# A change to a kernel

A Trainium2 kernel in raw Bass. Each change is traced through the code before it is run; then its result is given, and at the end why.

## The inputs

From the reference program:

~~~python
D_MODEL = 1024
BATCH = 1
SEQ = 512
DEPTH = 1
N_META = 16
BLOCK = 128
PAD = BLOCK - N_META
CHUNK = 64
HG_HEADS = D_MODEL // 128
HG_DK = 128
HG_DV = 128
HG_KDIM = HG_HEADS * HG_DK
HG_WIDTH = HG_HEADS * HG_DV
DA_HEADS = D_MODEL // 128
DA_D = 64
DA_WIDTH = DA_HEADS * 2 * DA_D
ROPE_DIM = DA_D // 4
ROPE_THETA = 500000.0
EPS = 1e-6
PROJ_SIZES = (HG_KDIM, HG_KDIM, HG_WIDTH, HG_WIDTH,
              DA_WIDTH, DA_WIDTH, DA_WIDTH, DA_WIDTH, D_MODEL, D_MODEL)
PROJ_WIDTH = sum(PROJ_SIZES)
kernel_name = "hgrn2_diffattn_gated_hybrid"
_drawn_inputs = setup_inputs
def setup_inputs(seed: int = 0) -> dict:
    key = jax.random.key(seed)
    ks = jax.random.split(key, 14)
    f32 = jnp.float32
    nrm = lambda k, shape, s: jax.random.normal(k, shape, f32) * s
    return {
        "x": nrm(ks[0], (BATCH, SEQ, D_MODEL), 1.0),
        "meta_tokens": nrm(ks[1], (N_META, D_MODEL), 1.0),
        "norm_g": 1.0 + nrm(ks[2], (DEPTH, D_MODEL), 0.02),
        "w_in": nrm(ks[3], (DEPTH, D_MODEL, PROJ_WIDTH), D_MODEL ** -0.5),
        "hg_lb_logits": nrm(ks[4], (DEPTH + 1, HG_KDIM), 0.5),
        "hg_norm_g": 1.0 + nrm(ks[5], (DEPTH, HG_DV), 0.02),
        "da_lambda": nrm(ks[6], (DEPTH, 4, DA_D), 0.1),
        "da_norm_g": 1.0 + nrm(ks[7], (DEPTH, 2 * DA_D), 0.02),
        "w_branch_a": nrm(ks[8], (DEPTH, HG_WIDTH, D_MODEL), HG_WIDTH ** -0.5),
        "w_branch_b": nrm(ks[9], (DEPTH, DA_WIDTH, D_MODEL), DA_WIDTH ** -0.5),
        "w_out": nrm(ks[10], (DEPTH, D_MODEL, D_MODEL), D_MODEL ** -0.5),
        "final_g": 1.0 + nrm(ks[11], (D_MODEL,), 0.02),
    }
def setup_inputs(seed=0):
    import zlib
    import numpy as np
    out = dict(_drawn_inputs(seed))
    spreads = {}
    factors = {'norm_g': 3.44, 'hg_norm_g': 8.0, 'da_norm_g': 8.0, 'final_g': 2.827}
    for name, (base, spread) in spreads.items():
        noise = np.random.default_rng([zlib.crc32(name.encode()), seed]).standard_normal(out[name].shape)
        drawn = base * np.exp(spread * noise) if base else spread * noise
        out[name] = __import__('jax').numpy.asarray(drawn.astype(out[name].dtype))
    for name, factor in factors.items():
        out[name] = (out[name] * factor).astype(out[name].dtype)
    return out
~~~

## The kernel

This version passes the check below. Parts that the changes do not touch are left out, as marked.

~~~python
from dataclasses import dataclass
import numpy as np
import concourse.bass as bass
from concourse import mybir
F32 = mybir.dt.float32
F32R = mybir.dt.float32r
BF16 = mybir.dt.bfloat16
U8 = mybir.dt.uint8
ALU = mybir.AluOpType
ACT = mybir.ActivationFunctionType
AX = mybir.AxisListType
P = 128
D = 1024
SEQ = 512
META = 16
TOK = META + SEQ
KT = D // P
HEADS = D // P
CH = SEQ // P
NT = CH + 1
EPS = 1e-6
LAM_INIT = 0.2
DA_D = 64
SCALE = DA_D ** -0.5
ROPE_DIM = DA_D // 4
ROPE_THETA = 500000.0
NEG = -1e30
HUGE = 3e38
LEVELS = [1 << i for i in range(7)]
SCRATCH = 4096
X_ORDER = (0, 1, CH, 2, 3)
HQ, HF, HI, HZ, AQ, AK, AV, AZ, GA, GB = (i * D for i in range(10))
UNIT = 1024
BLK = 512
SLOTS = 7
UNIT_SLOTS = 4
SLOT_OF = (0, 2, 3, 1)
SETS = 2
UNITS = 4
PARTS = 7
PAIRS = ((HI, HZ), (AV, AZ), (HF, HQ), (AK, AQ))
PAIRS_A_HEAD = len(PAIRS)
PART_ORDER = (0, 1, 4, 5, 3, 6, 2)
T_ORDER = (1, 5, 2, 4)
BY_VECTOR = (0, 1, 5, 6)
BY_DMA = (3, 2, 4)
FIRST = 2 * UNITS
UNITS_END = FIRST + 2 * UNITS
GATES = KT - 2
HEAD_PAIRS = PAIRS_A_HEAD * HEADS - 2
ALL_PAIRS = HEAD_PAIRS + GATES
B0 = UNITS_END + PARTS * ALL_PAIRS + 1
OPENED = 2 * UNITS
LOWS_OPENED = UNITS + 1
ORDER = [(d, 0) for d in range(4)] + [(d, 1) for d in range(4)] + [(d, j) for d in range(4, KT) for j in range(2)]
BRANCH_UNITS = len(ORDER)
# ... lines 57 to 62 stand in the diff
AT_STEPS = ["s0", "s1", "values", "t0", "s2", "a0", "t1", "a1", "t2", "s3", "a2", "t3", "a3", "turn"]
HG, AT = len(HG_STEPS), len(AT_STEPS)
FIRST_HG_AT = dict(zip(HG_STEPS, (2, 6, 10, 14, 17, 20, 23, 27, 29, 31, 35, 51)))
FIRST_AT_AT = dict(zip(AT_STEPS, (16, 16, 28, 31, 32, 34, 34, 36, 37, 40, 43, 48, 50, 57)))
HG_AT = dict(zip(HG_STEPS, (2, 7, 11, 14, 18, 22, 25, 28, 30, 33, 35, 52)))
AT_AT = dict(zip(AT_STEPS, (27, 27, 28, 33, 33, 35, 35, 37, 37, 39, 42, 46, 48, 55)))
@dataclass(frozen=True)
class Pair:
    q: object
    set: int
    loads: object
    gate: int = 0
    fours: object = 0
    adds: object = 0
def pair_of(h, p):
    q, loads = PAIRS_A_HEAD * h - 2 + p, 2 * h + 2 + p // 2
    if p % PAIRS_A_HEAD == PAIRS_A_HEAD - 1:
        return Pair(q, p % 2, loads, 0, h + 1 + p // PAIRS_A_HEAD)
    return Pair(q, p % 2, loads, 0, 0, (PAIRS_A_HEAD - 1) * h + p - 1)
def gate_pair(n):
    return Pair(HEAD_PAIRS + n, n % 2, 2 * HEADS + 2 + n // 2, n, HEADS + n + 1)
def constants():
    ident = np.eye(P, dtype=np.float32)
    q, k = np.arange(P)[:, None], np.arange(P)[None, :]
    bias = np.zeros((P, SEQ), np.float32)
    bias[:, SEQ - P:] = np.where(k <= q, np.float32(0), np.float32(NEG))
    masks = np.zeros((P, len(LEVELS), 2, 2, P // 2), np.uint8)
    s = np.arange(P)[:, None]
    j = np.arange(P // 2)[None, :]
    for i, m in enumerate(LEVELS):
        for back in range(2):
            t = (j // m) * 2 * m + m * (1 - back) + j % m
            masks[:, i, back, :, :] = ((s // (2 * m) == t // (2 * m)) & ((s // m) % 2 == back))[:, None, :]
    half = ROPE_DIM // 2
    inv = np.float32(ROPE_THETA) ** (-np.arange(half, dtype=np.float32) * np.float32(2.0) / np.float32(ROPE_DIM))
    ang = np.arange(TOK, dtype=np.float32)[None, :] * inv.astype(np.float32)[:, None]
    cos, sin = np.cos(ang), np.sin(ang)
    rope = np.zeros((P, 2, TOK), np.float32)
# ... lines 101 to 105 left out
def build(nc, x, meta_tokens, norm_g, w_in, lb_logits, hg_norm_g, da_lambda, da_norm_g,
# ... lines 107 to 120 left out
    w_hi, o = at("w_hi", [P, UNIT_SLOTS, UNIT], F32R, o)
    w_lo, o = at("w_lo", [P, UNIT_SLOTS, UNIT], F32R, o)
    region_o = o
    x_in, o2 = at("x_in", [P, NT, D], F32, region_o)
    g_in, o2 = at("g_in", [P, D], F32, o2)
    x_sq, o2 = at("x_sq", [P, D], F32, o2)
# ... lines 127 to 131 left out
    y_out, o3 = at("y_out", [P, CH, D], F32, region_o)
    y_sq, o3 = at("y_sq", [P, SEQ], F32, o3)
# ... lines 134 to 175 left out
    g_fin, o2 = at("g_fin", [P, D], F32, region_h)
# ... lines 177 to 181 left out
    m_hi, o2 = at("m_hi", [P, KT, SEQ], F32R, base)
    m_lo, o2 = at("m_lo", [P, KT, SEQ], F32R, o2)
    ob_hi, o2 = at("ob_hi", [P, KT, SEQ], F32R, base + 33792)
    x_res, o2 = at("x_res", [P, CH, D], F32, o2)
# ... lines 186 to 192 left out
    ss, ms, rstd, half_neg, ss2 = (cols(NT) for _ in range(5))
    nb, l_1, l_2, e_l = (cols(CH) for _ in range(4))
    nb_meta, r_2, c_2 = cols(2), cols(1), cols(1)
    ps = nc.alloc_psum_tensor("ps", [P, 8, 512], F32)
    def bank(i):
        return ps[:, i, :]
# ... lines 199 to 207 left out
    left_stored, right_stored = sem("left_stored"), sem("right_stored")
# ... lines 209 to 247 left out
    o_done, o_taken, o_sq, o_half, o_gained, o_ms, o_rstd, y_left, y_right = (sem(n) for n in (
        "o_done", "o_taken", "o_sq", "o_half", "o_gained", "o_ms", "o_rstd", "y_left", "y_right"))
# ... lines 250 to 274 left out
    def unit_hi(act, r, loads, slot, free, negate=False):
# ... lines 276 to 278 left out
        act.activation(w_hi[:, slot, :], raw_at(r), ACT.Copy).then_inc(hi_ready, 1)
        if negate:
            act.activation(w_lo[:, slot, :], raw_at(r), ACT.Copy, scale=-1.0).then_inc(unit_neg, 1)
    def unit_lo(eng, n, r, slot, ready):
        eng.wait_ge(hi_ready, n)
        eng.tensor_tensor(w_lo[:, slot, :], raw_at(r), w_hi[:, slot, :].bitcast(F32), ALU.subtract).then_inc(ready, 1)
    def part_hi(act, pr, *js):
        for j in js:
# ... lines 287 to 299 left out
            act.activation(part_at(w_hi, j), part_src(pr, j), ACT.Copy).then_inc(pair_hi[j], 1)
            if by_dma(pr, j):
                act.activation(part_at(w_lo, j), part_src(pr, j), ACT.Copy, scale=-1.0).then_inc(part_neg[j], 1)
    def part_lo(dve, pr, *js):
        for j in js:
            dve.wait_ge(pair_hi[j], pr.q + 1)
            dve.tensor_tensor(part_at(w_lo, j), part_src(pr, j), part_at(w_hi, j).bitcast(F32), ALU.subtract) \
                .then_inc(pair_lo[j], 1)
    def sum_2(dve, pr):
# ... lines 309 to 312 left out
        dve.tensor_tensor(a_11, w_sum[:, pr.set, :], a_11, ALU.add).then_inc(sum2_made, 1)
    def sum_4(dve, pr):
# ... lines 315 to 317 left out
        dve.tensor_tensor(a_1[:, BLK:], a_1[:, 0:BLK], a_1[:, BLK:], ALU.add).then_inc(sum4_made, 1)
    def walk(t, at_e, *dims):
        return bass.AP(t.tensor, t.offset + at_e, [list(t.ap[0])] + [list(d) for d in dims])
    HALF = SEQ // 2
# ... lines 322 to 342 left out
    with block:
        @block.sync
        def _(sp):
# ... lines 346 to 379 left out
            for i in range(CH):
                sp.dma_start(x_in[:, i, :], x[i * P:(i + 1) * P, :]).then_inc(x_loaded[i], 16)
                if i == 0:
                    sp.dma_start(g_in[:, :], norm_g.to_broadcast([P, D])).then_inc(norm_in, 16)
# ... lines 384 to 401 left out
            columns(0, HZ, 1)
            sp.wait_ge(lo_ready, 3)
            columns(0, AV, 2)
            sp.wait_ge(lo_ready, 4)
            columns(0, AZ, 3)
            sp.wait_ge(lo_ready, LOWS_OPENED)
            sp.wait_ge(unit_added[0], 16)
            sp.sem_inc(slot_free, 1)
            load_set(pair_of(0, 2), 1, PAIRS[2])
            sp.wait_ge(unit_added[1], 16)
            sp.wait_ge(unit_added[2], 16)
            sp.sem_inc(slot_free, 1)
            load_set(pair_of(0, 3), 1, PAIRS[3])
            with sp.Fori(0, HEADS - 2) as i:
                loads_of_head(i + 1, False)
            loads_of_head(HEADS - 1, True)
            for n in range(GATES):
                before = gate_pair(n - 2) if n >= 2 else pair_of(HEADS - 1, n + 2)
                load_pair(gate_pair(n), before, n + 2, (GA, GB))
            sp.dma_start(g_fin[:, :], final_g.rearrange("(a n) -> a n", a=1).to_broadcast([P, D])) \
                .then_inc(xres_loaded, 16)
            for u, (d, j) in enumerate(ORDER):
                if u < 4:
                    before = gate_pair(GATES - 2 + u // 2)
                    sp.wait_ge(pair_lo[6], before.q + 1)
                    if u % 2 == 1:
                        sp.wait_ge(*low_done(before, 2))
                        sp.wait_ge(*low_done(before, 4))
                else:
                    sp.wait_ge(lo_ready, LOWS_OPENED + u - 3)
                load(u % 4, (w_branch_a, w_branch_b)[j][d:d + 1, :, :])
            for half in range(2):
                for c in range(4):
                    u = BRANCH_UNITS + 4 * half + c
                    sp.wait_ge(lo_ready, LOWS_OPENED + u - 3)
                    load(u % 4, w_out[4 * half + c:4 * half + c + 1, :, :])
                if half == 0:
                    for i in range(CH):
# ... lines 440 to 446 stand in the diff
        def _(pool):
            pool.memset(half_neg, -0.5).then_inc(g_pre, 1)
            for tail in (pT[:, CH, :], v_b[:, CH, :], v_a[:, CH, :], k_tok[:, CH - 1, :]):
                pool.memset(tail, 0.0).then_inc(g_pre, 1)
            pool.wait_ge(g_pre, 1)
            for n, i in enumerate(X_ORDER):
                m = P if i < CH else META
                pool.wait_ge(x_ms, n + 1)
                pool.tensor_tensor(rstd[0:m, i:i + 1], ms[0:m, i:i + 1], half_neg[0:m, 0:1], ALU.pow) \
                    .then_inc(x_rstd, 1)
            def add_unit(n, r, slot):
                pool.wait_ge(unit_neg, n + 1)
                pool.sem_inc(adds_begun, 1)
                pool.dma_start(w_lo[:, slot, :], raw_at(r), accum_op=ALU.add).then_inc(unit_added[n], 16)
            def add_s3(pr):
                r = 2 * pr.set
                pool.wait_ge(w_loaded[r], 16 * pr.loads)
                pool.wait_ge(w_loaded[r + 1], 16 * pr.loads)
                pool.sem_inc(adds_begun, 1)
                pool.dma_start(raw_at(r + 1)[:, 0:BLK], raw_at(r)[:, 0:BLK], accum_op=ALU.add) \
                    .then_inc(s3_added[pr.set], 16)
            def add_s1(pr):
                pool.wait_ge(base_loaded[pr.set], sets_done(pr))
                pool.wait_ge(late_loaded[pr.set], sets_done(pr))
                pool.sem_inc(adds_begun, 1)
                pool.dma_start(w_sum[:, pr.set, :], raw_at(2 * pr.set + 1)[:, BLK:], accum_op=ALU.add) \
                    .then_inc(s1_added[pr.set], 16)
            def add_part(pr, j):
                pool.wait_ge(part_neg[j], pr.adds if j == 4 else pr.q + 1)
                pool.sem_inc(adds_begun, 1)
                pool.dma_start(part_at(w_lo, j), part_src(pr, j), accum_op=ALU.add).then_inc(part_added[j], 16)
            def rstd_pow(n):
                pool.wait_ge(ms_ready, n)
                pool.tensor_tensor(rstd[:, 0:CH], ms[:, 0:CH], half_neg[:, 0:CH], ALU.pow).then_inc(rstd_ready, 1)
            def head(h):
                p_0, p_1_, p_2, p_3 = (pair_of(h, p) for p in range(PAIRS_A_HEAD))
                for pr, after, ahead in ((p_0, p_1_, p_2), (p_1_, p_2, p_3)):
                    add_part(pr, 4)
# ... lines 485 to 524 left out
            for t in range(CH):
                pool.wait_ge(o_ms, t + 1)
                pool.tensor_tensor(rstd[:, t:t + 1], ms[:, t:t + 1], half_neg[:, 0:1], ALU.pow).then_inc(o_rstd, 1)
        @block.tensor
        def _(pe):
            def three(dst, w, rhs, start, stop):
                pe.matmul(dst, w[0], rhs[0], start=start, stop=False, skip_group_check=True)
                pe.matmul(dst, w[0], rhs[1], start=False, stop=False, skip_group_check=True)
                return pe.matmul(dst, w[1], rhs[0], start=False, stop=stop, skip_group_check=True)
# ... lines 534 to 559 left out
            def recurrent_in(s, b, k):
                if b:
                    return tuple(backwards(a, k) for a in (uT_hi, uT_lo))
                return tuple(a[:, k, META if s == 1 else 0:META + HALF] for a in (uT_hi, uT_lo))
            def section(s, slot, ks):
                for k in ks:
                    w = tuple(a[:, slot, k * P:(k + 1) * P] for a in (w_hi, w_lo))
                    if s in (0, 1, 4):
                        for b in range(2):
                            last = three(recurrent_out(s, b), w, recurrent_in(s, b, k), k == 0 and (s, b) != (1, 1),
                                         k == KT - 1)
                    elif s % 2 == 0:
                        for b in range(2):
                            rhs = tuple(a[:, k, b * (TOK // 2):(b + 1) * (TOK // 2)] for a in (uT_hi, uT_lo))
                            last = three(PAIR[:, b, :], w, rhs, k == 0, k == KT - 1)
                    else:
                        rhs = tuple(a[:, k, META:TOK] for a in (uT_hi, uT_lo))
                        last = three(bank(2), w, rhs, k == 0, k == KT - 1)
# ... lines 578 to 593 left out
            def part(pr, j, half, meta):
# ... lines 595 to 609 left out
                for k in (2 * half, 2 * half + 1):
                    if j in (0, 3):
                        dst = bank(0)[:, from_:META + HALF]
                        rhs = tuple(a[:, (0 if j == 0 else KT // 2) + k, from_:META + HALF] for a in (uT_hi, uT_lo))
                    elif j == 6:
                        dst = bank(2)[:, 0:HALF]
                        rhs = tuple(a[:, KT // 2 + k, META + HALF:TOK] for a in (uT_hi, uT_lo))
                    else:
                        dst = bank(2)[:, 0:HALF] if j == 1 else chain_of(pr)
                        rhs = tuple(a[:, T_ORDER.index(j), k, :] for a in (t_hi, t_lo))
                    w = tuple(part_at(a, j)[:, k * P:(k + 1) * P] for a in (w_hi, w_lo))
                    last = three(dst, w, rhs, j in (0, 1) and k == 0, k == KT // 2 - 1)
# ... lines 622 to 638 left out
            def half_section(s, half):
                pe.wait_ge(lo_ready, s + 1)
                pe.wait_ge(u_ready_lo, (3, NT)[half])
                for k in range(KT):
                    last = three(recurrent_out(s, half), tuple(a[:, s + 3 & 3, k * P:(k + 1) * P] for a in (w_hi, w_lo)),
# ... lines 644 to 849 left out
            for u, (d, j) in enumerate(ORDER):
                if u == 0:
                    pe.wait_ge(c21_taken, ALL_PAIRS - 1)
                elif u == 1:
                    pe.wait_ge(c11_taken, ALL_PAIRS)
                elif u == 2:
                    pe.wait_ge(c12_out, ALL_PAIRS)
                elif u == 3:
                    pe.wait_ge(c21_taken, ALL_PAIRS)
                elif (d, j) == (0, 1):
                    pe.wait_ge(oalo_ready, 8)
                if d >= 4:
                    pe.wait_ge(y_taken, 2 * (d - 4) + j + 1)
                pe.wait_ge(lo_ready, LOWS_OPENED + u + 1)
                for k in range(KT):
                    w = tuple(a[:, SLOT_OF[u % 4], k * P:(k + 1) * P] for a in (w_hi, w_lo))
                    last = three(bank(Y_BANKS[j][d % 4]), w, tuple(a[:, k, :] for a in branches[j]), k == 0, k == KT - 1)
                last.then_inc(w_used, 2)
                if u == 0:
                    for half in range(2):
                        part(gate_pair(GATES - 1), 4, half, False)
            pe.wait_ge(y_taken, 2 * KT - 4)
            def project(j, c, t):
                for k in range(2):
                    mt = tuple(a[:, 2 * c + k, t * P:(t + 1) * P] for a in (m_hi, m_lo))
                    ws = tuple(a[:, SLOT_OF[c], 512 * k:512 * (k + 1)] for a in (w_hi, w_lo))
                    last = three(bank(OUT_BANKS[j][t]), mt, ws, c == 0 and k == 0, c == 3 and k == 1)
                return last
            for c in range(4):
                pe.wait_ge(lo_ready, LOWS_OPENED + BRANCH_UNITS + c + 1)
                pe.wait_ge(mlo_ready, 2 * c + 2)
                for t in range(CH):
                    last = project(0, c, t)
                    if c == 3 and t < CH - 1:
                        last.then_inc(o_done, 1)
                last.then_inc(w_used, 2)
            pe.wait_ge(y_taken, 2 * KT)
            for t in range(CH):
# ... lines 888 to 894 stand in the diff
            act.dma_start(ident[:, :], c_ident).then_inc(ident_in, 16)
            act.dma_start(x_in[0:META, CH, :], meta_tokens).then_inc(meta_in, 16)
            act.wait_ge(g_pre, 1)
            act.activation(warm, half_neg, ACT.Square)
            act.sem_inc(og_ready, 2)
            act.sem_inc(hg_done, HG)
            act.sem_inc(at_done, AT)
            act.sem_inc(gate_ready, 2)
            def square_x(n):
                i = X_ORDER[n]
                m = P if i < CH else META
                act.wait_ge(*((x_loaded[i], 16) if i < CH else (meta_in, 16)))
                if n > 0:
                    act.wait_ge(x_squared, n)
                act.activation(x_sq[0:m, :], x_in[0:m, i, :], ACT.Square, accum_out=ss[0:m, i:i + 1]) \
                    .then_inc(x_squared, 1)
            def turned_x(n):
                i = X_ORDER[n]
                act.wait_ge(x_turned, n + 1)
                if i == CH:
                    act.activation(uT_hi[:, :, 0:META], bank(3)[:, 0:KT * META].rearrange("p (k t) -> p k t", k=KT),
                                   ACT.Copy).then_inc(u_ready_hi, 1)
                    return
                for g in range(2):
                    ins = act.activation(uT_hi[:, 4 * g:4 * g + 4, META + i * P:META + (i + 1) * P],
                                         bank(4 + 2 * (i % 2) + g).rearrange("p (k t) -> p k t", k=4), ACT.Copy)
                ins.then_inc(u_ready_hi, 1)
            square_x(0)
            square_x(1)
            square_x(2)
            turned_x(0)
            square_x(3)
            turned_x(1)
            unit_hi(act, 0, 1, 3, None)
            turned_x(2)
            square_x(4)
            turned_x(3)
# ... lines 932 to 940 left out
            def first_take(s):
                act.wait_ge(w_used, 2 * s + 2)
                if s == 0:
                    act.activation(kk[:, 0:META], ps[:, 0, 0:META], ACT.Tanh, scale=0.5)
                    act.activation(pair(kk[:, META:]), ps[:, 0:2, META:META + HALF], ACT.Tanh, scale=0.5) \
# ... lines 946 to 948 left out
                elif s == 1:
                    act.activation(q_1[:, :, 0:P], bank(2).rearrange("p (c t) -> p c t", c=CH), ACT.Copy) \
                        .then_inc(sec_taken, 1)
                elif s == 2:
                    act.activation(pair(kT[:, :]), PAIR, ACT.Copy).then_inc(sec_taken, 1)
                else:
                    act.activation(qT[:, :], bank(2), ACT.Copy).then_inc(sec_taken, 1)
            def take_first(s):
                act.wait_ge(w_used, FIRST + 2 * (s - 4) + 2)
                if s == 4:
                    act.activation(vT_a[:, 0:META], ps[:, 0, 0:META], ACT.Copy)
                    act.activation(pair(vT_a[:, META:]), ps[:, 0:2, META:META + HALF], ACT.Copy).then_inc(sec_taken, 1)
                elif s == 6:
                    act.activation(pair(vT_b[:, :]), PAIR, ACT.Copy).then_inc(sec_taken, 1)
                else:
                    act.wait_ge(gate_ready, 2 if s == 5 else 3)
                    act.activation(th_z[:, :], bank(2), ACT.Tanh, scale=0.5).then_inc(th_ready, 1)
            def t_high(i, sum_, n):
                act.wait_ge(sum_, n)
                act.activation(t_hi[:, i, :, :], t_raw[:, i, :, :], ACT.Copy).then_inc(t_hi_ready, 1)
# ... lines 969 to 978 left out
            def save_p1(pr):
                act.wait_ge(w_used, used(pr, 1))
                act.wait_ge(c22_out, pr.q)
                act.activation(p_1[:, :], bank(2)[:, 0:HALF], ACT.Copy).then_inc(p1_saved, 1)
            def save_p50(pr):
                act.wait_ge(w_used, used(pr, 5))
                act.wait_ge(c12_out, pr.q)
                act.activation(p_50[:, :], chain_of(pr), ACT.Copy).then_inc(p50_saved, 1)
            def seed(pr, normed=None):
# ... lines 988 to 992 left out
                act.activation(chain_of(pr), bank(0)[:, META:META + HALF], ACT.Copy, scale=-1.0) \
                    .then_inc(seeded, 1)
            def gate_11(d, pr):
                act.wait_ge(w_used, used(pr, 3))
                act.activation(gates_at(d)[0][:, 0:HALF], bank(0)[:, META:META + HALF], ACT.Tanh, scale=0.5) \
                    .then_inc(c11_taken, 1)
            def gate_21(d, pr):
                act.wait_ge(w_used, used(pr, 4))
                act.activation(gates_at(d)[1][:, 0:HALF], chain_of(pr), ACT.Tanh, scale=0.5) \
                    .then_inc(c21_taken, 1)
            def gate_rest(d, pr):
# ... lines 1004 to 1006 left out
                act.activation(g_b[:, HALF:], g_b[:, HALF:], ACT.Tanh, scale=0.5)
                act.activation(g_a[:, HALF:], g_a[:, HALF:], ACT.Tanh, scale=0.5).then_inc(g_tanh, 1)
            def f_of(h):
                hcol = bass.ds(h, 1)
                act.activation(f[:, :], kk[:, :], ACT.Identity, scale=f_mul[:, hcol], bias=f_add[:, hcol])
                act.activation(kk[:, :], kk[:, :], ACT.Identity, scale=f_neg[:, hcol], bias=f_mul[:, hcol]) \
                    .then_inc(f_ready, 1)
            def square(h, branch, b, done, step):
                act.wait_ge(done, step)
                act.activation(sq[:, :, :].rearrange("p c d -> p (c d)"), bank(b), ACT.Square) \
                    .then_inc(o_squared, 1)
            def norm(h, branch, b):
# ... lines 1019 to 1021 left out
                for c in range(CH):
                    ins = act.activation(on[:, c, :], bank(b)[:, c * P:(c + 1) * P], ACT.Copy, scale=rstd[:, c:c + 1])
                ins.then_inc(on_ready, 1)
            def exps(h, b):
                act.wait_ge(nb_ready, 4 * h + b + 1)
                n = n_keys(b)
                for comp in range(2):
                    e, at_nb = (e1, e2)[comp][:, b % 2, 0:n], 2 * (b % 2) + comp
                    act.activation(e, e, ACT.Exp, bias=nb[:, at_nb:at_nb + 1], scale=-1.0,
                                   accum_out=(l_1, l_2)[comp][:, b:b + 1]).then_inc(exp_done, 1)
            def probs_out(h, b):
                act.wait_ge(at_done, atn(h, f"t{b}"))
                if b == 0:
                    act.activation(v_b[0:META, CH, :], bank(B_T)[0:META, 256:256 + P], ACT.Copy)
                act.activation(pT[:, 0:b + 1, :].rearrange("p j q -> p (j q)"), bank(B_T)[:, 0:(b + 1) * P], ACT.Copy)
                act.activation(pT[0:META, CH, :], bank(B_T if b < CH - 1 else B_A)[0:META, 3 * P:], ACT.Copy) \
                    .then_inc(pT_ready, 1)
            def values_out(h, b, v, done, step, ready):
                act.wait_ge(done, step)
                act.activation(v[:, 0:CH, :].rearrange("p c d -> p (c d)"), bank(b), ACT.Copy).then_inc(ready, 1)
            def rotated_hi(h, n):
                act.wait_ge(rotated, 2 * h + n + 1)
                act.activation((kT_hi, qT_hi)[n][:, :], (kT, qT)[n][:, :], ACT.Copy).then_inc(rothi_ready, 1)
            def c_11(h, p, last):
# ... lines 1046 to 1048 left out
                if p == 0:
                    act.wait_ge(hg_done, hg(h - 1, "values"))
                    act.activation(vT_a[:, 0:META + HALF], src, ACT.Copy).then_inc(c11_taken, 1)
                elif p == 1:
                    act.wait_ge(at_done, atn(h - 1, "t0"))
                    act.activation(vT_b[:, 0:META + HALF], src, ACT.Copy).then_inc(c11_taken, 1)
                elif p == 2:
# ... lines 1056 to 1058 left out
                    else:
                        act.activation(kk[:, 0:META + HALF], src, ACT.Tanh, scale=0.5).then_inc(c11_taken, 1)
                else:
# ... lines 1062 to 1064 left out
                    else:
                        act.activation(kT[:, 0:META + HALF], src, ACT.Copy).then_inc(c11_taken, 1)
            def c_21(h, p, last):
# ... lines 1068 to 1070 left out
                if p < 2:
                    act.wait_ge(og_ready, 2 * h + 1 + p)
                    act.activation((gate_a, gate_b)[p][:, 0:HALF], src, ACT.Copy).then_inc(c21_taken, 1)
                elif last:
                    gate_21(p - 2, pr)
                elif p == 2:
                    act.activation(q_1[:, 0:CH // 2, 0:P], src.rearrange("p (c t) -> p c t", t=P), ACT.Copy) \
                        .then_inc(c21_taken, 1)
                else:
                    act.activation(qT[:, 0:HALF], src, ACT.Copy).then_inc(c21_taken, 1)
            def tanh_z(h, branch):
# ... lines 1082 to 1085 left out
                act.activation(th_z[:, :], (gate_a, gate_b)[branch][:, :], ACT.Tanh, scale=0.5).then_inc(th_ready, 1)
            def keys_out(h):
                act.wait_ge(hg_done, hg(h, "keys"))
                act.activation(k_tok[:, 0:CH - 1, :].rearrange("p c d -> p (c d)"), bank(B_A)[:, 0:(CH - 1) * P],
                               ACT.Copy)
                act.activation(k_tok[0:META, CH - 1, :], bank(B_A)[0:META, (CH - 1) * P:], ACT.Copy) \
                    .then_inc(ktok_ready, 1)
            def k_rest(h):
                act.wait_ge(c12_out, pair_of(h, 2).q + 1)
                act.wait_ge(c11_taken, pair_of(h, 2).q + 1)
                act.activation(kk[:, META + HALF:], kk[:, META + HALF:], ACT.Tanh, scale=0.5).then_inc(k_tanh, 1)
# ... lines 1097 to 1226 left out
            def branch_hi(u):
                raw = u % 4
                loads = gate_pair(GATES - 1).loads + 1 + u // 4
                if u < UNIT_SLOTS:
                    free = B0 + 2 if u == 3 else UNITS_END + PARTS * (ALL_PAIRS - 1) + min(2 * SLOT_OF[u] + 2, PARTS)
                else:
                    free = B0 + 2 * (u - UNIT_SLOTS) + 2
                unit_hi(act, raw, loads, SLOT_OF[raw], free)
            def split_hi(branch, e):
                hi, full = ((oa_hi, oa), (ob_hi, ob))[branch]
                act.activation(hi[:, 2 * e:2 * e + 2, :], full[:, 2 * e:2 * e + 2, :], ACT.Copy).then_inc(oahi_ready, 1)
# ... lines 1238 to 1256 left out
                    branch_hi(0)
                gate_rest(n + 1, before)
                gate_11(n + 2, pr)
                if more:
                    part_hi(act, more, 3)
                    if n < 4:
                        act.wait_ge(og_ready, 2 * HEADS + 2)
                        split_hi(0, n)
                    part_hi(act, more, 2)
                else:
                    for u in (1, 2):
                        branch_hi(u)
            gate_21(KT - 1, gate_pair(GATES - 1))
            gate_rest(KT - 1, gate_pair(GATES - 1))
            branch_hi(3)
            for e in range(4):
                split_hi(1, e)
            def merge_hi(d):
                act.wait_ge(m_sum, d + 1)
                act.activation(m_hi[:, d, :], t_m[:, 0, :], ACT.Copy, scale=0.5).then_inc(mhi_ready, 1)
            for u, (d, j) in enumerate(ORDER):
                branch_hi(u + 4)
                if j == 1:
                    merge_hi(d)
            for u in range(BRANCH_UNITS + 4, ALL_UNITS):
                branch_hi(u)
            def square_out(j, t):
                act.wait_ge(o_taken, CH * j + t + 1)
                if j + t > 0:
                    act.wait_ge(o_sq, CH * j + t)
                act.activation(y_sq[:, :], y_out[:, t, 512 * j:512 * (j + 1)], ACT.Square,
                               accum_out=(ss, ss2)[j][:, t:t + 1]).then_inc(o_sq, 1)
            def finish_left(t):
                act.wait_ge(o_gained, t + 1)
                act.wait_ge(o_rstd, t + 1)
                act.activation(y_out[:, t, 0:512], y_out[:, t, 0:512], ACT.Copy, scale=rstd[:, t:t + 1]) \
                    .then_inc(y_left, 1)
                act.wait_ge(y_left, t + 1)
# ... lines 1295 to 1303 stand in the diff
            def pre(ins):
                own[0] += 1
                ins.then_inc(v_pre, 1)
                return own[0]
            def norm_x(n):
                i = X_ORDER[n]
                m = P if i < CH else META
                dve.wait_ge(x_rstd, n + 1)
                if n == 0:
                    dve.wait_ge(norm_in, 16)
                    for half, ready in enumerate((x_half, x_normed)):
                        part = x_in[:, i, 512 * half:512 * (half + 1)]
                        dve.scalar_tensor_tensor(part, part, rstd[:, i:i + 1], g_in[:, 512 * half:512 * (half + 1)],
                                                 ALU.mult, ALU.mult).then_inc(ready, 1)
                    return
                dve.scalar_tensor_tensor(x_in[0:m, i, :], x_in[0:m, i, :], rstd[0:m, i:i + 1], g_in[0:m, :],
                                         ALU.mult, ALU.mult).then_inc(x_normed, 1)
            def mean_x(n):
                i = X_ORDER[n]
                m = P if i < CH else META
                dve.wait_ge(x_squared, n + 1)
                dve.tensor_scalar(ms[0:m, i:i + 1], ss[0:m, i:i + 1], 1.0 / D, EPS, ALU.mult, ALU.add) \
                    .then_inc(x_ms, 1)
            def turned_x(n):
                i = X_ORDER[n]
                dve.wait_ge(u_ready_hi, n + 1)
                if i == CH:
                    dve.tensor_tensor(uT_lo[:, :, 0:META], bank(3)[:, 0:KT * META].rearrange("p (k t) -> p k t", k=KT),
                                      uT_hi[:, :, 0:META].bitcast(F32), ALU.subtract).then_inc(u_ready_lo, 1)
                    return
                for g in range(2):
                    lo, hi = (a[:, 4 * g:4 * g + 4, META + i * P:META + (i + 1) * P] for a in (uT_lo, uT_hi))
                    ins = dve.tensor_tensor(lo, bank(4 + 2 * (i % 2) + g).rearrange("p (k t) -> p k t", k=4),
                                            hi.bitcast(F32), ALU.subtract)
                ins.then_inc(u_ready_lo, 1)
            mean_x(0)
            norm_x(0)
            mean_x(1)
# ... lines 1342 to 1359 left out
            pre(dve.tensor_tensor(lam_pr[:, :, :], lam_in[:, 0:4:2, :], lam_in[:, 1:4:2, :], ALU.mult))
            dve.wait_ge(v_pre, 2)
            pre(dve.tensor_reduce(lam2, lam_pr[:, :, :], AX.X, ALU.add))
# ... lines 1363 to 1366 left out
            pre(dve.tensor_scalar(gain_a, lbt[:, 2 * HEADS:2 * HEADS + 1], 0.5, None, ALU.mult))
            pre(dve.tensor_scalar(gain_b, lbt[:, 2 * HEADS + 1:2 * HEADS + 2], 0.5 * (1.0 - LAM_INIT), None, ALU.mult))
# ... lines 1369 to 1374 left out
            n = pre(dve.tensor_tensor(e_1, e_0, e_1, ALU.add))
# ... lines 1376 to 1378 left out
            n = pre(dve.tensor_tensor(e_1, e_0, e_m, ALU.mult))
            dve.wait_ge(v_pre, n)
            pre(dve.tensor_scalar(f_mul, e_1, -0.5, 0.5, ALU.mult, ALU.add))
            n = pre(dve.tensor_scalar(f_neg, e_1, 0.5, -0.5, ALU.mult, ALU.add))
            dve.wait_ge(v_pre, n)
            n = pre(dve.tensor_tensor(f_add, e_1, f_mul, ALU.add))
# ... lines 1385 to 1393 left out
            dve.tensor_tensor(t1, t1, uT_lo[:, k_1, half_1].bitcast(F32), ALU.add).then_inc(t1_sum, 1)
# ... lines 1395 to 1403 left out
            def opening(h, mark, chain):
                if isinstance(h, int) and h == 0:
                    dve.wait_ge(k_tanh, 1)
                    dve.wait_ge(sec_taken, 2)
                    dve.tensor_scalar(f[:, :], kk[:, :], f_mul[:, 0:1], f_add[:, 0:1], ALU.mult, ALU.add)
                    chain(dve.tensor_scalar(kk[:, :], kk[:, :], f_neg[:, 0:1], f_mul[:, 0:1], ALU.mult, ALU.add))
# ... lines 1410 to 1415 left out
                dve.tensor_tensor(q_1[:, :, P:].rearrange("p (r i) t -> p r i t", r=2), odd,
                                  walk(f[:, META:], 1, (HALF - 1, 2), (P, 2), (2, P // 2)), ALU.mult).then_inc(k_ready, 1)
                mark(dve.tensor_tensor_scan(to_end[:, META - 2::-1], f[:, META - 1:0:-1], f[:, META - 1:0:-1], 1.0,
                                            ALU.mult, ALU.bypass))
                mark(dve.tensor_tensor(qq[:, :].rearrange("p (c t) -> p c t", c=CH), q_1[:, :, 0:P],
                                       f[:, META:].rearrange("p (c t) -> p c t", c=CH), ALU.mult))
# ... lines 1422 to 1431 left out
            dve.tensor_tensor(t2, uT_hi[:, k_2, half_2].bitcast(F32), t1, ALU.add).then_inc(t2_sum, 1)
            dve.wait_ge(t2_sum, 1)
            dve.tensor_tensor(t2, t2, uT_lo[:, k_2, half_2].bitcast(F32), ALU.add).then_inc(t2_sum, 1)
# ... lines 1435 to 1443 left out
            def t4_lo():
                dve.wait_ge(t4_sum, 1)
                dve.tensor_tensor(t4, t4, uT_lo[:, k_2, half_1].bitcast(F32), ALU.add).then_inc(t4_sum, 1)
# ... lines 1447 to 1449 left out
            def t3_add():
                dve.wait_ge(t3_sum, 1)
                dve.tensor_tensor(t3, t3, uT_lo[:, k_1, half_2].bitcast(F32), ALU.add).then_inc(t3_sum, 1)
# ... lines 1453 to 1470 left out
            def head(h, last):
# ... lines 1472 to 1513 left out
                def gate(branch):
# ... lines 1515 to 1518 left out
                    dve.scalar_tensor_tensor(g, th_z[:, :], 1.0, z, ALU.add, ALU.mult).then_inc(gate_ready, 1)
                first_products = ps[:, B_S:B_S + 2, 0:384].rearrange("p b (c t) -> p b c t", c=2)
                def next_level(m, taken=None):
# ... lines 1522 to 1530 left out
                    if m == LEVELS[-1]:
                        dve.tensor_tensor(k_of, k_of, after, ALU.mult)
                        dve.tensor_tensor(q_of, q_of, ahead, ALU.mult).then_inc(lvl_ready, 1)
                    else:
                        mark(dve.tensor_tensor(k_of, k_of, after, ALU.mult))
                        dve.tensor_tensor(q_of, q_of, ahead, ALU.mult)
# ... lines 1537 to 1539 left out
                    if m == 1:
                        chain(dve.tensor_tensor(
                            aa[:, :, :].rearrange("p (r i) t -> p r i t", r=2), first_products[:, :, :, 0:P],
                            walk(ident[:, :], 0, (0, 2), (0, 2), (1, P)), ALU.mult))
                    if m > 1 and taken != 0:
                        dve.wait_ge(lvl_taken, 7 * h + LEVELS.index(m))
                    mark(dve.tensor_tensor(t_of[2 * m], tk[:, :, 0], tk[:, :, 1], ALU.mult))
# ... lines 1547 to 1564 left out
                def norm_sum(branch):
                    if branch == 1:
                        mark(dve.scalar_tensor_tensor(e_l, l_1, EPS, l_1, ALU.mult, ALU.mult))
                    dve.wait_ge(o_squared, 2 * h + branch + 1)
                    chain(dve.tensor_reduce(ss[:, 0:CH], sq[:, :, :], AX.X, ALU.add))
                    if branch == 0:
                        dve.tensor_scalar(ms[:, 0:CH], ss[:, 0:CH], 1.0 / P, EPS, ALU.mult, ALU.add) \
                            .then_inc(ms_ready, 1)
                    else:
                        dve.scalar_tensor_tensor(ms[:, 0:CH], ss[:, 0:CH], 1.0 / P, e_l, ALU.mult, ALU.add) \
                            .then_inc(ms_ready, 1)
                def gated(branch):
# ... lines 1577 to 1579 left out
                    dve.scalar_tensor_tensor(out_h, bank((B_S, B_T)[branch]), (gain_a, gain_b)[branch],
                                             (gate_a, gate_b)[branch][:, :], ALU.mult, ALU.mult) \
# ... lines 1582 to 1585 left out
                def turn_pairs(t, lo):
                    n = t.shape[1]
                    chained()
                    dve.tensor_tensor(t, t, rope[:, 0, lo:lo + n], ALU.mult)
                    mark(dve.tensor_tensor(shuf[:, 0:n], shuf[:, 0:n], rope[:, 1, lo:lo + n], ALU.mult))
                def add_pairs(t):
                    chained()
                    return dve.tensor_tensor(t, t, shuf[:, 0:t.shape[1]], ALU.add)
# ... lines 1594 to 1597 left out
                def masked(b):
# ... lines 1599 to 1604 left out
                    if b == CH - 1:
                        for comp in range(2):
                            first[comp] = nb_meta[:, comp:comp + 1]
                            mark(dve.tensor_tensor_reduce(
                                e[comp][:, 0:META], bank(B_T)[:, comp * META:(comp + 1) * META], bias[:, 0:META],
                                -SCALE, HUGE, ALU.add, ALU.min, first[comp]))
                        chained()
                        dve.sem_inc(scores_seen, 1)
                    for comp in range(2):
                        at_nb = 2 * (b % 2) + comp
                        ins = dve.tensor_tensor_reduce(
                            e[comp][:, at_k:n], bank(B_S + comp)[:, s_from(b):s_from(b) + m], bias[:, SEQ - m:], -SCALE, first[comp],
                            ALU.add, ALU.min, nb[:, at_nb:at_nb + 1])
                    ins.then_inc(nb_ready, 1)
                def probs(b):
# ... lines 1620 to 1623 left out
                    chain(dve.scalar_tensor_tensor(c_2, l_1[:, b:b + 1], neg_lam, r_2, ALU.mult, ALU.mult))
                    dve.scalar_tensor_tensor(p1, p2, c_2, p1, ALU.mult, ALU.add).then_inc(p_ready, 1)
                p_0, p_1_, p_2, p_3 = (pair_of(h, p) for p in range(PAIRS_A_HEAD))
                p_4 = pair_of(h + 1, 0)
                def key_meta():
                    chained()
                    dve.tensor_tensor(kk[:, 0:META - 1], kk[:, 0:META - 1], to_end[:, 0:META - 1], ALU.mult)
# ... lines 1631 to 1633 left out
                def states():
                    dve.wait_ge(hg_done, hg(h, "sums"))
                    chain(dve.tensor_copy(st[:, 0, :], bank(B_A)[:, 0:P]))
                    for c in range(CH - 1):
                        ins = dve.scalar_tensor_tensor(st[:, c + 1, :], st[:, c, :], t_of[128][:, c:c + 1],
                                                       bank(B_A)[:, (c + 1) * P:(c + 2) * P], ALU.mult, ALU.add)
# ... lines 1640 to 1804 left out
            def branch_lo(u):
                unit_lo(dve, OPENED + u + 1, u % 4, SLOT_OF[u % 4], lo_ready)
# ... lines 1807 to 1840 left out
            def merge(d):
# ... lines 1842 to 1844 left out
                for b in range(2):
# ... lines 1846 to 1849 left out
                    dve.scalar_tensor_tensor(t_m[:, b, :], gates_at(d)[b], 1.0, bank(Y_BANKS[b][d % 4]),
                                             ALU.add, ALU.mult).then_inc(y_taken, 1)
                dve.wait_ge(y_taken, 2 * d + 2)
                dve.tensor_tensor(t_m[:, 0, :], t_m[:, 0, :], t_m[:, 1, :], ALU.add).then_inc(m_sum, 1)
            def merge_lo(d):
                dve.wait_ge(mhi_ready, d + 1)
                dve.scalar_tensor_tensor(m_lo[:, d, :], t_m[:, 0, :], 0.5, m_hi[:, d, :].bitcast(F32),
                                         ALU.mult, ALU.subtract).then_inc(mlo_ready, 1)
            for u, (d, j) in enumerate(ORDER):
                branch_lo(u + 4)
                if j == 1:
                    merge(d)
                    merge_lo(d)
            for u in range(BRANCH_UNITS + 4, ALL_UNITS):
                branch_lo(u)
            dve.wait_ge(xres_loaded, 16 * (CH + 1))
            def add_x(j, t):
                if (j, t) == (0, CH - 1):
                    dve.wait_ge(w_used, B0 + 2 * (BRANCH_UNITS + 4))
                else:
                    dve.wait_ge(o_done, t + 1 if j == 0 else CH + t)
                dve.tensor_tensor(y_out[:, t, 512 * j:512 * (j + 1)], bank(OUT_BANKS[j][t]),
                                  x_res[:, t, 512 * j:512 * (j + 1)], ALU.add).then_inc(o_taken, 1)
            def gain_left(t):
                dve.wait_ge(o_sq, t + 1)
                dve.tensor_scalar(ss[:, t:t + 1], ss[:, t:t + 1], 1.0 / D, EPS, ALU.mult, ALU.add) \
                    .then_inc(o_half, 1)
                dve.tensor_tensor(y_out[:, t, 0:512], y_out[:, t, 0:512], g_fin[:, 0:512], ALU.mult) \
                    .then_inc(o_gained, 1)
            def mean(t):
                dve.wait_ge(o_half, t + 1)
                dve.wait_ge(o_sq, CH + t + 1)
                dve.scalar_tensor_tensor(ms[:, t:t + 1], ss2[:, t:t + 1], 1.0 / D, ss[:, t:t + 1], ALU.mult,
                                         ALU.add).then_inc(o_ms, 1)
            def finish_right(t):
                dve.wait_ge(o_rstd, t + 1)
                dve.scalar_tensor_tensor(y_out[:, t, 512:], y_out[:, t, 512:], rstd[:, t:t + 1], g_fin[:, 512:],
                                         ALU.mult, ALU.mult).then_inc(y_right, 1)
            for t in range(CH):
# ... lines 1889 to 1898 stand in the diff
    import concourse.bacc as bacc
    from concourse.bass_utils import run_bass_kernel_spmd as run
    nc = bacc.Bacc("TRN2", target_bir_lowering=False, num_devices=1, dynamic_dma_scratch_size=SCRATCH)
    arrays, args = {}, []
    laid = {n: np.ascontiguousarray(inputs[n]) for n in _INS}
    for n in ("w_in", "w_branch_a", "w_branch_b"):
        w = laid[n].reshape(KT, P, -1, P)
        laid[n] = np.ascontiguousarray(w.transpose(2, 1, 0, 3)).reshape(-1, P, D)
    laid["w_out"] = np.ascontiguousarray(laid["w_out"].reshape(4, 2, P, 2, 512).transpose(3, 0, 2, 1, 4)).reshape(8, P, D)
    laid.update(constants())
    for name, a in laid.items():
        arrays[f"in_{name}"] = a
        args.append(nc.dram_tensor(f"in_{name}", a.shape, mybir.dt.from_np(a.dtype), kind="ExternalInput").ap())
    args.append(nc.dram_tensor("out_0", (1, SEQ, D), F32, kind="ExternalOutput").ap())
    build(nc, *args)
    r = run(nc, [arrays], core_ids=[0])
    return r.results[0]["out_0"]
~~~

## The check

Each version is built for the chip and then run in the instruction-level simulator with its race detector on. The run must end, and the outputs must be finite and agree with the reference within bounds. A version can fail by a data race, a semaphore race, a deadlock, NaN or inf, wrong values, a read of memory that it has not written, or a refusal by the build. The simulator fills memory that was never written with NaN and refuses most reads of bytes that still belong to an earlier tile. The race detector takes semaphore waits and drains, with what follows from them, as order. Queue order serves between TensorE's matmuls and transposes, except in the row-tile case below; on another engine it does not order a compute instruction's write after an earlier compute instruction's read, whatever the distance. It also counts as data races, when nothing orders them, two engines on one PSUM bank and 32-partition quadrant, reads included; two matmuls from different row tiles of one tiling mode into one bank and quadrant; and two Pool instructions in which different Q7 cores both read or both write the same 16 partitions, the cores being counted from each operand's start partition. A wait on an engine's compute instruction covers its earlier compute instructions. Most reads of SBUF or PSUM bytes last written under another tensor's name are refused, padding included.

## Change 1, to the kernel above

~~~diff
--- before.py
+++ after.py
@@ -57,6 +57,8 @@
 ALL_UNITS = BRANCH_UNITS + 8
 Y_BANKS = ((1, 0, 2, 3), (4, 5, 6, 7))
 OUT_BANKS = ((1, 4, 0, 5), (2, 6, 3, 7))
+LAST_BANKS = (7, 5)
+LAST = 416
 SLOTS_FIRST = 8 * UNITS + 4 * PARTS - 2
 SLOTS_A_HEAD = 2 * PARTS * PAIRS_A_HEAD
 HG_STEPS = ["l1", "l2", "l4", "l8", "l16", "l32", "l64", "keys", "values", "sums", "out", "turn"]
@@ -440,7 +442,8 @@
                         sp.dma_start(x_res[:, i, :], x[i * P:(i + 1) * P, :]).then_inc(xres_loaded, 16)
             for i in range(CH):
                 sp.wait_ge(y_right, i + 1)
-                sp.dma_start(out[i * P:(i + 1) * P, 512:], y_out[:, i, 512:]).then_inc(right_stored, 16)
+                at_n = 512 if i < CH - 1 else LAST
+                sp.dma_start(out[i * P:(i + 1) * P, at_n:], y_out[:, i, at_n:]).then_inc(right_stored, 16)
             sp.wait_ge(left_stored, 16 * CH)
             sp.wait_ge(right_stored, 16 * CH)
         @block.gpsimd
@@ -888,7 +891,17 @@
                 for c in range(4):
                     if t == 0:
                         pe.wait_ge(lo_ready, LOWS_OPENED + BRANCH_UNITS + 4 + c + 1)
-                    last = project(1, c, t)
+                    if t < CH - 1:
+                        last = project(1, c, t)
+                if t < CH - 1:
+                    last.then_inc(o_done, 1)
+            pe.wait_ge(o_taken, CH)
+            for q in range(2):
+                for k in range(KT):
+                    mt = tuple(a[:, k, (CH - 1) * P:CH * P] for a in (m_hi, m_lo))
+                    ws = tuple(a[:, SLOT_OF[k // 2], 512 * (k % 2) + HALF * q:512 * (k % 2) + HALF * (q + 1)]
+                               for a in (w_hi, w_lo))
+                    last = three(bank(LAST_BANKS[q])[:, 0:HALF], mt, ws, k == 0, k == KT - 1)
                 last.then_inc(o_done, 1)
         @block.scalar
         def _(act):
@@ -1295,9 +1308,20 @@
                 act.dma_start(out[t * P:(t + 1) * P, 0:512], y_out[:, t, 0:512]).then_inc(left_stored, 16)
             for t in range(CH):
                 square_out(0, t)
-            for t in range(CH):
+            for t in range(CH - 1):
                 square_out(1, t)
                 finish_left(t)
+            for q in range(2):
+                act.wait_ge(o_taken, 2 * CH + q)
+                act.wait_ge(o_sq, 2 * CH + q - 1)
+                act.activation(y_sq[:, 0:HALF], y_out[:, CH - 1, 512 + HALF * q:512 + HALF * (q + 1)], ACT.Square,
+                               accum_out=ss2[:, CH - 1 + q:CH + q]).then_inc(o_sq, 1)
+            act.wait_ge(o_gained, CH)
+            act.wait_ge(o_rstd, CH)
+            act.activation(y_out[:, CH - 1, 0:LAST], y_out[:, CH - 1, 0:LAST], ACT.Copy, scale=rstd[:, CH - 1:CH]) \
+                .then_inc(y_left, 1)
+            act.wait_ge(y_left, CH)
+            act.dma_start(out[(CH - 1) * P:, 0:LAST], y_out[:, CH - 1, 0:LAST]).then_inc(left_stored, 16)
         @block.vector
         def _(dve):
             own = [0]
@@ -1889,10 +1913,29 @@
                 add_x(0, t)
             for t in range(CH):
                 gain_left(t)
-            for t in range(CH):
+            for t in range(CH - 1):
                 add_x(1, t)
                 mean(t)
                 finish_right(t)
+            def last_half(q):
+                return y_out[:, CH - 1, 512 + HALF * q:512 + HALF * (q + 1)]
+            def last_gain(q):
+                dve.wait_ge(o_sq, 2 * CH + q)
+                dve.tensor_tensor(last_half(q), last_half(q), g_fin[:, 512 + HALF * q:512 + HALF * (q + 1)], ALU.mult) \
+                    .then_inc(o_gained, 1)
+            for q in range(2):
+                dve.wait_ge(o_done, 2 * CH - 1 + q)
+                dve.tensor_tensor(last_half(q), bank(LAST_BANKS[q])[:, 0:HALF],
+                                  x_res[:, CH - 1, 512 + HALF * q:512 + HALF * (q + 1)], ALU.add).then_inc(o_taken, 1)
+                dve.wait_ge(o_sq, 2 * CH + q)
+                dve.wait_ge(o_half, CH + q)
+                dve.scalar_tensor_tensor((ss, ms)[q][:, CH - 1:CH], ss2[:, CH - 1 + q:CH + q], 1.0 / D,
+                                         ss[:, CH - 1:CH], ALU.mult, ALU.add).then_inc((o_half, o_ms)[q], 1)
+                last_gain(q)
+            dve.wait_ge(o_gained, CH + 2)
+            dve.wait_ge(o_rstd, CH)
+            dve.tensor_scalar(y_out[:, CH - 1, LAST:], y_out[:, CH - 1, LAST:], rstd[:, CH - 1:CH], None, ALU.mult) \
+                .then_inc(y_right, 1)
 _INS = ["x", "meta_tokens", "norm_g", "w_in", "hg_lb_logits", "hg_norm_g", "da_lambda", "da_norm_g",
         "w_branch_a", "w_branch_b", "w_out", "final_g"]
 def kernel(**inputs):
~~~

### Trace

1. The diff, in order.
   - Constants: `LAST_BANKS = (7, 5)`, `LAST = 416`.
   - Sync: the last store on `right_stored` starts at column 416.
   - TensorE: right-half projection for t = 3 leaves bank 7 alone and becomes two 256-column groups in banks 7 and 5, with a new wait on `o_taken` and two `o_done` increments.
   - ScalarE: two squares of 256 columns into `ss2` columns 3 and 4, then a scale and store of columns 0:416.
   - VectorE: for t = 3, two adds, two mean steps, two gains and one scale of columns 416:1024. Semaphores are `o_taken`, `o_half`, `o_ms`, `o_gained`, `y_right`.

2. `o_done` counts. The first projection increments for t = 0..2, giving 3. The second increments for t = 0, 1, 2, giving 4, 5, 6. The context line `last.then_inc(o_done, 1)` now sits at the depth of the body of `for q`, so it fires at 7 and 8. `add_x(1, t)` waits `CH + t` = 4, 5, 6; the new adds wait `2 * CH - 1 + q` = 7, 8. Each wait names the right group.

3. Weights and moving operands of the last row. `project(1, c, t)` uses `m` index `2 * c + k` with slot `SLOT_OF[c]`, columns `512 * k`. The new code has k = 0..7: k = 0 gives slot `SLOT_OF[0]`, column 0; k = 5 gives `SLOT_OF[2]`, column 512; k = 7 gives `SLOT_OF[3]`, column 512. For q = 1 it adds 256, ending at 1024, inside `UNIT`. Token columns are 384:512. The products equal the old ones. The `lo_ready` waits run at t = 0 for all four c and precede these reads; at t = 3 the loop body issues nothing. No later unit is loaded, so the slots stay.

4. Does bank 7 or bank 5 still hold something wanted? Bank 7 last held the branch output `Y_BANKS[1][3]`, read by `merge(7)`; `pe.wait_ge(y_taken, 2 * KT)` stands before. Bank 5 is `OUT_BANKS[0][3]`, read by `add_x(0, 3)`, the fourth `o_taken` increment. `pe.wait_ge(o_taken, CH)` needs 4, and the fifth increment comes from the same engine later. While q = 0 fills bank 7, VectorE may read banks 2, 6 and 3; while q = 1 fills bank 5, it may read bank 7. No bank is shared. The first matmul of each group has start set; the Trainium skill's "PSUM — Partial Sum Buffer" says this clears the written bits over the whole bank in the written quadrants, and each bank carries only one open group.

5. Can the `o_taken` wait hang? `add_x(0, 3)` waits `w_used` at `B0 + 2 * (BRANCH_UNITS + 4)`, incremented by the c = 3 trip of the first projection, already issued. It does not depend on the second projection. The wait can be met.

6. ScalarE against VectorE counts. `o_taken`: 4 after left adds, 5, 6, 7 after right adds, then 8 and 9. The squares wait 5, 6, 7, then `2 * CH + q` = 8, 9. `o_sq`: 4, then 7, then 8 and 9. Before q = 0 ScalarE waits 7, before q = 1 it waits 8, so the reuse of `y_sq[:, 0:HALF]` is ordered. VectorE waits 8 and 9. `HALF` is 256, defined in `build`.

7. Is `ss2[:, 4:5]` within its tensor and written first? `ss2` comes from `cols(NT)`, NT = 5, so column 4 exists. The square for q = 1 writes it by `accum_out`; VectorE reads it after `o_sq` 9. Column 3 likewise after 8.

8. The mean. `gain_left` takes `o_half` to 4, with `ss[:, 3]` = left sum / D + EPS. At q = 0 the wait is 4 and `ss[:, 3]` gains `ss2[:, 3] / D`, raising `o_half` to 5. At q = 1 the wait is 5 and the result goes to `ms[:, 3]`, raising `o_ms` from 3 to 4. The tuple choices `(ss, ms)[q]` and `(o_half, o_ms)[q]` agree. EPS enters once. Pool's fourth trip waits `o_ms` 4 and gives `o_rstd` 4.

9. The gain on each right half. `last_gain(q)` overwrites what ScalarE squared and what VectorE's own add wrote. The add raises `o_taken` to 8 + q, the square waits for that, and the gain waits for `o_sq` 8 + q; thus both the read-after-write and write-after-read are closed by that chain. The q = 1 add touches columns 768:1024, while the q = 0 square reads 512:768.

10. The final scales. `o_gained` is 4 after the left gains, 5 and 6 after the right ones. VectorE waits 6 and `o_rstd` 4, then scales 416:1024; columns 416:512 were gained by `gain_left(3)`, earlier on the same engine and covered by the wait. ScalarE waits `o_gained` 4 and scales 0:416. The two ranges meet at 416 without overlap. Was the left square of 416:512 finished? `gain_left(3)` waited `o_sq` 4. Each column gets gain once and rstd once.

11. Stores. `y_left` reaches 3 from `finish_left` and 4 from the new copy; the issuing engine waits `CH` before storing 0:416. `left_stored` receives 4 × 16 = 64, the awaited value. `y_right` receives 3 plus 1 = 4, and Sync's i = 3 store then takes 416:1024. All output columns are covered without overlap, and `right_stored` reaches 64.

12. Could the ends wait on each other? ScalarE reaches q = 0 after `finish_left(2)`, needing `o_rstd` 3, which follows `o_ms` 3. VectorE reaches its q = 0 add after `finish_right(2)`, needing the same. VectorE then needs `o_sq` 8, produced before ScalarE asks for `o_rstd` 4. TensorE needs nothing after `o_taken` 4. No cycle forms.

13. Operands. The two `tensor_tensor` adds have one PSUM input and one SBUF input with fp32 output. The skill's PSUM page allows one PSUM tensor input for VectorE. The final `tensor_scalar` takes a [P, 1] fp32 scalar, as the kernel's `f_mul` use does. The 256-column output is below one bank. No allocation is added.

14. Weighing: the riskiest new access is the q = 1 group writing bank 5 after `add_x(0, 3)` read it, closed by `pe.wait_ge(o_taken, CH)`. The in-place right gains are closed by `dve.wait_ge(o_sq, 2 * CH + q)`. All counts match and no fault was found; the forecast is a pass.

Verdict before the run: it passes the check (chance of passing: 93 in 100).

### Result

The version passed the check.

## Why change 1 passed

A near version failed with a data race:

~~~text
PsumBankConflict: PSUM bank conflict (core 0): DVE READ(ps) and the earlier PE WRITE(ps) both use PSUM bank 7, partitions 0-31, and nothing orders them: the earlier instruction is PE instruction #4753 and engine DVE is only synchronized with PE instructions through #4729.
Prior Instruction I-3784 :  PE Matmult out=[dt.float32@ps_set+3584:[[4096, 128], [1, 256]]] in=[dt.float32r@w_hi_56_set+1536:[[4096, 128], [1, 256]], dt.float32r@m_lo_107_set+3968:[[4096, 128], [1, 128]]] start_tensor_calc=False stop_tensor_calc=True tile_size=(128, 128) tile_position=(0, 0)  update:S[o_done]++1
[cut]
~~~

From that version to this one:

~~~diff
--- before.py
+++ after.py
@@ -1925,5 +1925,5 @@
                     .then_inc(o_gained, 1)
             for q in range(2):
-                dve.wait_ge(o_done, 2 * CH - 2 + q)
+                dve.wait_ge(o_done, 2 * CH - 1 + q)
                 dve.tensor_tensor(last_half(q), bank(LAST_BANKS[q])[:, 0:HALF],
                                   x_res[:, CH - 1, 512 + HALF * q:512 + HALF * (q + 1)], ALU.add).then_inc(o_taken, 1)
~~~

The easiest place to break is the handoff of PSUM bank 7 from TensorE to VectorE. `o_done` stands at 3 after the left projections and at 6 after the right ones for t = 0 to 2. The two new column groups raise it to 7 and 8, into `LAST_BANKS = (7, 5)`. The adds wait on `2 * CH - 1 + q`, which is 7 and 8, so each read starts only after its own group's last matmul.

The near version waited on `2 * CH - 2 + q`, that is 6 and 7. Its message names the matmul writing `ps_set+3584` (7 * 512, bank 7) with weights at `+1536` (slot 1, column 512, q = 0, k = 7) and `m_lo` at `+3968`. VectorE was synchronized only through #4729. That is 24 before #4753, the eight k of three matmuls in the q = 0 group, so value 6 covered none of them.

The rule that two engines on one bank and quadrant need an order comes from the check and the message. The Trainium skill's "PSUM — Partial Sum Buffer" describes the same collision as a hardware error.

The opposite direction, TensorE refilling bank 5 after `add_x(0, 3)` read it, is closed by `pe.wait_ge(o_taken, CH)`. A version without that wait: not run.

The trace in hindsight. The forecast was right. Step 2 decided it: it recounted `o_done` to 6 before the new groups and matched the waits 7 and 8 to the increments 7 and 8, which is the exact line the near version got wrong. Step 4 closed the refill of bank 5. Step 14 named bank 5 as the riskiest access; the near run shows bank 7 fails if the wait is one lower, while bank 5 without its wait was not run. Step 7 takes the width of `ss2` from `cols(NT)`, whose body is left out. The pass settles for the simulator that this column is usable and that the waits in step 12 form no cycle.

To carry over. When one PSUM group is split into two with separate completion increments, recount the semaphore to each new group's last matmul and check that each reader waits for that value, not the one before.
